# A change to a kernel

A Trainium2 kernel in raw Bass. Each change is traced through the code before it is run; then its result is given, and at the end why.

## The inputs

From the reference program:

~~~python
D_MODEL = 1024
BATCH = 1
SEQ = 256
DEPTH = 4
GRID_W = 64
CTX_LEN = 256
N_MIXERS = 3
N_A = (DEPTH + 2) // 3
N_B = (DEPTH + 1) // 3
N_C = DEPTH // 3
DA_HEADS = 8
DA_HEAD_DIM = D_MODEL // (2 * DA_HEADS)
Q_BLOCK = 128
RET_HEADS = 4
RET_QK_DIM = D_MODEL // RET_HEADS
RET_V_DIM = 2 * RET_QK_DIM
RET_CHUNK = 128
NA_HEADS = 16
NA_HEAD_DIM = D_MODEL // NA_HEADS
NA_KH = 8
NA_KW = 16
FFN_HIDDEN = -(-8 * D_MODEL // (3 * 256)) * 256
ROPE_BASE = 10000.0
EPS = 1e-6
F32 = jnp.float32
kernel_name = 'hybrid_diffattn_retention_natten_prefix_trunk'
_drawn_inputs = setup_inputs
def setup_inputs(seed: int = 0) -> dict:
    key = jax.random.key(seed)
    ks = jax.random.split(key, 24)
    D = D_MODEL
    def nrm(k, shape, s):
        return jax.random.normal(k, shape, F32) * s
    gamma0 = 1.0 - 2.0 ** (-5.0 - jnp.arange(RET_HEADS, dtype=F32))
    decay_base = jnp.log(gamma0) - jnp.log1p(-gamma0)
    ret_in_w = 2 * RET_HEADS * RET_QK_DIM + 2 * RET_HEADS * RET_V_DIM
    return {
        'x': nrm(ks[0], (BATCH, SEQ, D), 1.0),
        'c': nrm(ks[1], (BATCH, D), 1.0),
        'ctx': nrm(ks[2], (BATCH, CTX_LEN, D), 1.0),
        'c_ctx': nrm(ks[3], (D,), 1.0),
        'w_ada': nrm(ks[4], (DEPTH, D, 6 * D), 0.5 * D ** -0.5),
        'b_ada': nrm(ks[5], (DEPTH, 6 * D), 0.02),
        'norm_g': 1.0 + nrm(ks[6], (DEPTH, 2, D), 0.02),
        'ffn_in': nrm(ks[7], (DEPTH, D, 2 * FFN_HIDDEN), D ** -0.5),
        'ffn_out': nrm(ks[8], (DEPTH, FFN_HIDDEN, D), FFN_HIDDEN ** -0.5),
        'final_g': 1.0 + nrm(ks[9], (D,), 0.02),
        'da_w_qkv': nrm(ks[10], (N_A, D, 3 * D), D ** -0.5),
        'da_w_o': nrm(ks[11], (N_A, D, D), D ** -0.5),
        'da_lambda': nrm(ks[12], (N_A, 4, DA_HEAD_DIM), 0.1),
        'da_subln': 1.0 + nrm(ks[13], (N_A, 2 * DA_HEAD_DIM), 0.02),
        'ret_w_in': nrm(ks[14], (N_B, D, ret_in_w), D ** -0.5),
        'ret_w_o': nrm(ks[15], (N_B, RET_HEADS * RET_V_DIM, D), (RET_HEADS * RET_V_DIM) ** -0.5),
        'ret_decay': decay_base[None, None, :] + nrm(ks[16], (N_B, 2, RET_HEADS), 0.1),
        'na_w_qkv': nrm(ks[17], (N_C, D, 3 * D), D ** -0.5),
        'na_w_o': nrm(ks[18], (N_C, D, D), D ** -0.5),
        'na_rpb': nrm(ks[19], (N_C, NA_HEADS, 2 * NA_KH - 1, 2 * NA_KW - 1), 0.02),
    }
def setup_inputs(seed=0):
    import zlib
    import numpy as np
    out = dict(_drawn_inputs(seed))
    spreads = {}
    factors = {'norm_g': 3.697, 'final_g': 7.923, 'da_lambda': 4.369, 'da_subln': 7.722, 'na_rpb': 64.0}
    for name, (base, spread) in spreads.items():
        noise = np.random.default_rng([zlib.crc32(name.encode()), seed]).standard_normal(out[name].shape)
        drawn = base * np.exp(spread * noise) if base else spread * noise
        out[name] = __import__('jax').numpy.asarray(drawn.astype(out[name].dtype))
    for name, factor in factors.items():
        out[name] = (out[name] * factor).astype(out[name].dtype)
    return out
~~~

## The kernel

This version passes the check below. Parts that the changes do not touch are left out, as marked.

~~~python
import math
from contextlib import ExitStack
import numpy as np
import concourse.bass as bass
from concourse import mybir
F32 = mybir.dt.float32
F32R = mybir.dt.float32r
F16 = mybir.dt.float16
ALU = mybir.AluOpType
ACT = mybir.ActivationFunctionType
AX = mybir.AxisListType
P = 128
D = 1024
KT = D // P
SEQ = 256
CTX = 256
TOK = SEQ + CTX
DEPTH = 4
GRID_W = 64
ROWS = SEQ // GRID_W
# ... lines 21 to 62 left out
def shape_tables():
# ... lines 64 to 85 left out
    return {"da_rope": da_rope, "ret_rope": ret_rope, "ret_exp": ret_exp,
            "na_mask": np.concatenate([mask, mask], 0), "ident": np.eye(P, dtype=np.float32)}
class Links:
# ... lines 89 to 94 left out
    def loop(self, trips, per):
        return _LinkedLoop(self, trips, per)
class _LinkedLoop:
    def __init__(self, links, trips, per):
        self.links, self.trips, self.per = links, trips, per
        self.start = links.n
        self.loop = links.eng.Fori(0, trips)
    def __enter__(self):
        i = self.loop.__enter__()
        self.links.base, self.links.n = i * self.per + self.start, 0
        return i
    def __exit__(self, *error):
        if error[0] is None:
            assert self.links.n == self.per, self.links.n
        self.links.base, self.links.n = 0, self.start + self.trips * self.per
        return self.loop.__exit__(*error)
class Layer:
    def __init__(self, sem, li, first_unit):
        self.li, self.kind, self.par = li, KINDS[li], li % 2
        self.n, self.nf = first_unit, first_unit + MIXER_UNITS[self.kind]
        self.zq = li < DEPTH - 1
        self.W = TOK if self.zq else SEQ
        self.na = self.kind == 2
        self.da = sum(k == 0 for k in KINDS[:li])
        self.banks = 6 if self.zq else 4
        self.groups = (3 if self.zq else 2) * (2 if self.na else 1)
        self.first = (5 if self.kind != 1 else 6) if self.zq else KT
        self.half_done = sem(f"half_done_{li}")
        self.v_done = sem(f"v_done_{li}")
        self.v_act = sem(f"v_act_{li}")
        self.v_dve = sem(f"v_dve_{li}")
        self.s_done = sem(f"s_done_{li}")
        self.osq_ready = sem(f"osq_ready_{li}")
        self.oms_done = sem(f"oms_done_{li}")
        self.ors_ready = sem(f"ors_ready_{li}")
        self.y_ready = sem(f"y_ready_{li}")
        self.y_hi_ready = sem(f"y_hi_ready_{li}")
        self.y_lo_ready = sem(f"y_lo_ready_{li}")
        if self.kind == 1:
            self.darg_ready = sem(f"darg_ready_{li}")
            self.dexp_ready = sem(f"dexp_ready_{li}")
            self.rot_ready = sem(f"rot_ready_{li}")
            self.zcopy_ready = sem(f"zcopy_ready_{li}")
            self.sT_ready = sem(f"sT_ready_{li}")
            self.o_done = sem(f"o_done_{li}")
            self.silu_g = sem(f"silu_g_{li}")
            self.osum_step = sem(f"osum_step_{li}")
        else:
            self.qk_dve = sem(f"qk_dve_{li}")
            self.qk_act = sem(f"qk_act_{li}")
            self.negmax = sem(f"negmax_{li}")
            self.e_ready = sem(f"e_ready_{li}")
            self.a_ready = sem(f"a_ready_{li}")
            self.t_done = sem(f"t_done_{li}")
            self.aT_ready = sem(f"aT_ready_{li}")
            self.vst_ready = sem(f"vst_ready_{li}")
            self.pv_done = sem(f"pv_done_{li}")
        self.silu_ready = sem(f"silu_ready_{li}")
        self.u_free = sem(f"u_free_{li}")
        self.u_hi_ready = sem(f"u_hi_ready_{li}")
        self.u_lo_ready = sem(f"u_lo_ready_{li}")
        self.out_done = sem(f"out_done_{li}")
def ada_start(li):
    return ADA_MIXER if li == 0 else MOD * (li + 1)
def ada_last(li):
    return MOD * (li + 2) - ada_start(li) - sum(trips * per for trips, per in ADA_TRIPS)
def first_unit_of(c):
# ... lines 162 to 167 stand in the diff
    return (0, 1, 2, 4, 5, 3) if L.zq and not L.na else tuple(range(L.banks))
def trunk(nc, xT_in, cond_in, weights, ada_w, ada_b, gains, final_g, lam_in, subln_in, decay_in,
          rpb_in, da_rope_in, ret_rope_in, ret_exp_in, na_mask_in, ident_in, out, layers=DEPTH):
    with ExitStack() as ctx:
        def sb(name, shape, dt=F32, at=ctx):
            return at.enter_context(nc.sbuf_tensor(name, shape, dt))
        def sem(name):
            return ctx.enter_context(nc.semaphore(name))
        mod = sb("mod", [P, 2, MOD, 2])
        amp = sb("amp", [P, 2, 2, KT, 2])
        ada_sum = sb("ada_sum", [P, LOOPED, 2])
        bias_ada = sb("bias_ada", [P, DEPTH, MOD])
        gain = sb("gain", [P, DEPTH, 2, KT])
        gain_f = sb("gain_f", [P, KT])
        eps_c = sb("eps_c", [P, 1])
        one_c = sb("one_c", [P, 1])
        ones = sb("ones", [P, P])
        ident = sb("ident", [P, P])
        lam_sum = sb("lam_sum", [P, 2, 2])
        neg_lam = sb("neg_lam", [P, 2])
        subln = sb("subln", [P, 2])
        logit = sb("logit", [P, 2 * RET_HEADS])
        log_g = sb("log_g", [P, 2, RET_HEADS])
        lg_cur = sb("lg_cur", [P, 2])
        sb("before_weights", [P, 8])
        w_raw = sb("w_raw", [P, RING, D])
        w_hi = sb("w_hi", [P, RING, D], F32R)
        w_lo = sb("w_lo", [P, RING, D], F32R)
        xT = sb("xT", [P, KT, TOK])
        h_hi = sb("h_hi", [P, KT, TOK], F32R)
        h_lo = sb("h_lo", [P, KT, TOK], F32R)
        lnm = sb("lnm", [P, TOK])
        ssum_rstd = sb("ssum_rstd", [P, 2, TOK])
        ssum, rstd = ssum_rstd[:, 0, :], ssum_rstd[:, 1, :]
        tmp = sb("tmp", [P, 2, TOK])
        lg_t = ssum[:, 0:8 * RET_HEADS].rearrange("p (k a) -> p k a", k=4)
        with ExitStack() as s:
            u_hi = sb("u_hi", [P, JT, TOK], F32R, s)
            u_lo = sb("u_lo", [P, JT, TOK], F32R, s)
            ada_raw = sb("ada_raw", [P, ADA_RING, D], F32, s)
        with ExitStack() as s:
            sb("before_cond", [P, 2 * JT - 4, TOK], F32, s)
            cond_l = sb("cond_l", [P, 2, D], F32, s)
        with ExitStack() as s:
            ada_first = sb("ada_first", [P, 12, D], F32, s)
            sb("behind_values", [P, 4 * SEQ], F32, s)
            ada_rest = sb("ada_rest", [P, 8, D], F32, s)
            cond_0 = sb("cond_0", [P, 2, D], F32, s)
            dump_0 = sb("dump_0", [P, D], F32, s)
        with ExitStack() as s:
# ... lines 218 to 221 left out
            v_st = sb("v_st", [P, 4, P], F32, s)
            qT = sb("qT", [P, TOK], F32, s)
            kT = sb("kT", [P, TOK], F32, s)
            with ExitStack() as s2:
# ... lines 226 to 228 left out
                a_x = sb("a_x", [P, 2, TOK], F32, s2)
                a_z = sb("a_z", [P, 2, CTX], F32, s2)
                aT = sb("aT", [P, 3, TOK], F32, s2)
                d_st = sb("d_st", [P, 4, 8], F32, s2)
                rpb_rows = sb("rpb_rows", [NA_HEADS * 7, RPB_PAD], F32, s2)
            with ExitStack() as s2:
# ... lines 235 to 237 left out
                n_x = sb("n_x", [P, 2, 2, TOK], F32, s2)
                n_z = sb("n_z", [P, 2, 2, CTX], F32, s2)
                nT = sb("nT", [P, 2, 3, TOK], F32, s2)
# ... lines 241 to 251 left out
        rpb_skew = nc.dram_tensor("rpb_skew", (NA_HEADS * 7, GRID_W, RPB_PAD), F32, kind="Internal").ap()
        low_banks = ctx.enter_context(nc.psum_tensor("low_banks", [P, 4, TOK], F32))
        high_banks = ctx.enter_context(nc.psum_tensor("high_banks", [P, 4, TOK], F32))
        bank = [low_banks[:, b, :] for b in range(4)] + [high_banks[:, b, :] for b in range(4)]
# ... lines 256 to 259 left out
        hi_ready, lo_ready, unit_used = sem("hi_ready"), sem("lo_ready"), sem("unit_used")
# ... lines 261 to 285 left out
        for L in plan:
            apart += [KT - L.first, 4 if L.zq else 0]
# ... lines 288 to 300 left out
        def _(sp):
# ... lines 302 to 325 left out
            def ada_rest_load(g):
                a, s, slots = ADA_GROUPS[g]
                for j, slot in enumerate(slots):
                    ada_chunk(a + j, slot).then_inc(rest_loaded[s], 16)
            def ada_load(li, r, i, per):
                sp.wait_ge(ada_done, i * per + (r + ada_start(li) - 1))
                sp.dma_start(ada_raw[:, r % 2, :], ada_w[bass.ds(i * per + (r + ada_start(li)), 1)]
# ... lines 333 to 347 left out
            for dst, src in ((subln, subln_in), (ident, ident_in), (gain_f, final_g)):
                sp.dma_start(dst[:, :], src).then_inc(small_in, 16)
# ... lines 350 to 372 left out
            sp.wait_ge(plan[0].vst_ready, KT)
# ... lines 374 to 378 left out
            def bias_load(L, t, slot, reused):
# ... lines 380 to 382 left out
                for sub in range(2):
                    for qr in range(ROWS):
                        src = bass.AP(tensor=rpb_skew.tensor, offset=(ROWS - 1 - qr) * row + GRID_W - 1,
                                      ap=[[7 * row, NA_HEADS], [RPB_PAD - 1, GRID_W], [row, ROWS], [1, GRID_W]])
                        lo = GRID_W * (qr % 2)
                        dst = bias[lo:lo + GRID_W, slot, sub, qr // 2, :].rearrange("p (r k) -> p r k", k=GRID_W)
                        sp.dma_start(dst, src[bass.ds(t * 2 + sub, 1)].rearrange("a c r k -> (a c) r k"))\
                          .then_inc(bias_in[slot], 16)
            for L in plan:
                if L.na:
# ... lines 393 to 405 left out
                if L.li + 1 < layers:
# ... lines 407 to 413 left out
                    for trips, per in ADA_TRIPS:
                        with sp.Fori(0, trips) as i:
                            for j in range(RING):
                                loads(at + j, i, RING)
                                for k in range(j * per // RING, (j + 1) * per // RING):
                                    ada_load(L.li, r + k, i, per)
                        at += trips * RING
                        r += trips * per
                    per = ada_last(L.li) // 8
                    for k in range(8):
                        loads(at)
                        for j in range(per):
                            ada_load(L.li, r + k * per + j, 0, 0)
# ... lines 427 to 433 left out
        def _(pool):
# ... lines 435 to 438 left out
            with pool.Fori(0, (UN - KT) // RING) as i:
                for r in range(RING):
                    for j, part in enumerate(HALVES):
# ... lines 442 to 445 left out
        def _(pe):
            def mm(dst, lhsT, rhs, start, stop, **kw):
                return nc.tensor.matmul(dst, lhsT, rhs, start=start, stop=stop, **kw)
            def three(dst, stat, mov, start, stop, **kw):
                mm(dst, stat[0], mov[0], start, False, **kw)
                mm(dst, stat[0], mov[1], False, False, **kw)
                return mm(dst, stat[1], mov[0], False, stop, **kw)
# ... lines 453 to 459 left out
            def unit(n, slot, dst, src, W, k0=0, start=True, stop=True, tiles=range(KT), at=0):
                if tiles[0] < KT // 2:
                    first(n)
                for k in tiles:
                    if k == max(KT // 2, tiles[0]):
                        take(n)
                    last = three(dst[:, at:W], weight(slot, k * P, k * P + P),
                                 (src[0][:, k0 + k, at:W], src[1][:, k0 + k, at:W]),
                                 start and k == 0, stop and k == KT - 1)
                return last
            H = (h_hi, h_lo)
            def last_square_sum(q):
                pe.wait_ge(ssum_step[0], KT * (q + 1) - 1)
                b = bank[MS_BANKS[q % 2][0]][:, COLS[0]]
                mm(b, ones[:, :], ssum[:, COLS[0]], True, False)
                pe.wait_ge(sq_ready[0], KT * (q + 1))
                mm(b, ones[:, :], tmp[:, 1, COLS[0]], False, True).then_inc(ms_done[0], 1)
                pe.sem_inc(ssum_step[0], 1)
            def rows(slot, banks, c, tiles, q=None):
                for k in tiles:
                    if q is not None:
                        pe.wait_ge(h_ready[c], q * KT + k + 1)
                    for g, b in enumerate(banks):
# ... lines 483 to 504 left out
            def square_sum(q, c):
# ... lines 506 to 508 left out
                mm(bank[MS_BANKS[q % 2][c]][:, COLS[c]], ones[:, :], ssum[:, COLS[c]], True, True).then_inc(ms_done[c], 1)
            def value_blocks(L, slot, blocks, k, half=0):
                for tb in blocks:
                    last = three(bank[V_BANKS[half][tb]][:, :], tuple(t[:, k, tb * P:tb * P + P] for t in H),
# ... lines 513 to 516 left out
            def first_values(L):
                for k in range(KT):
# ... lines 519 to 522 left out
                    for c in range(2):
                        pe.wait_ge(h_full_ready[c], k + 1)
                        for half in (1, 0):
                            for tb in (2 * c, 2 * c + 1):
                                last = mm(bank[V_BANKS[half][tb]][:, :], h_full[:, k % 2, tb * P:tb * P + P],
                                          w_raw[:, (2 * s + half) % RING, k % 2 * 512:k % 2 * 512 + 512],
                                          k == 0, k == KT - 1)
                                if k == KT - 1 and (tb, half) != (3, 0):
                                    last.then_inc(L.v_done, 1)
                    if k % 2:
                        last.then_inc(unit_used, 2)
                    else:
                        last.then_inc(h_full_used, 1)
                for c in range(2):
                    pe.wait_ge(h_ready[c], KT)
                pe.wait_ge(L.v_act, 1)
            def first_square_sum():
                for i in range(WARM):
                    mm(bank[0][:, 0:P], ones[:, :], ones[:, :], True, True)
                for m in range(KT):
                    pe.wait_ge(sq_ready[0], m + 1)
                    for c in range(2):
                        last = mm(bank[MS_BANKS[0][c]][:, COLS[c]], ones[:, :], tmp[:, m % 2, COLS[c]], m == 0, m == KT - 1)
                        if m == KT - 1:
                            last.then_inc(ms_done[c], 1)
                    if m < KT - 1:
                        last.then_inc(ssum_step[0], 1)
                pe.sem_inc(ssum_step[0], 1)
            def values(L, q):
                for s in range(4):
                    for k in (2 * s, 2 * s + 1):
                        if k % 2 == 0:
                            first(L.n + s)
                        else:
                            take(L.n + s)
                        pe.wait_ge(h_ready[0], q * KT + k + 1)
                        value_blocks(L, L.n + s, (0, 1), k)
                        if k == KT // 2 + 1:
                            square_sum(q, 1)
                for s in range(4):
                    for k in (2 * s, 2 * s + 1):
                        pe.wait_ge(h_ready[1], q * KT + k + 1)
                        last = value_blocks(L, L.n + s, (2, 3), k)
                    last.then_inc(unit_used, 1)
                for s in range(4):
                    for k in (2 * s, 2 * s + 1):
                        if k % 2 == 0:
                            first(L.n + 4 + s)
                        else:
                            take(L.n + 4 + s)
                        last = value_blocks(L, L.n + s, range(4), k, 1)
                    last.then_inc(unit_used, 1)
                pe.wait_ge(L.v_act, 3)
            def attention(L):
                n = L.n + KT
# ... lines 578 to 618 stand in the diff
                    mm(bank[dst][:, 0:L.W], ones[:, :], tmp[:, 1, 0:L.W], True, True).then_inc(L.oms_done, 1)
                def score(j):
                    lo, hi = 64 * (j % 2), 64 * (j % 2) + 64
                    if j < 4:
                        qb = j // 2
                        last = mm(bank[j][:, :], qT[lo:hi, qb * P:qb * P + P], kT[lo:hi, :], True, True)
                    else:
                        for qb in range(2):
                            last = mm(bank[j][:, qb * CTX:qb * CTX + CTX],
                                      qT[lo:hi, SEQ + qb * P:SEQ + qb * P + P], kT[lo:hi, SEQ:TOK], True, True)
                    last.then_inc(L.s_done, 1)
                def copied():
                    pe.wait_ge(L.v_act, 4)
                    pe.wait_ge(L.v_dve, 4)
# ... lines 633 to 640 stand in the diff
                    if place >= 1:
# ... lines 642 to 650 stand in the diff
                        score(j)
                def tile_da(t, slot, place):
                    if place >= 2:
                        ahead = 0 if L.zq else Q_AHEAD
                        unit(t * 2 + n, slot, bank[6], H, L.W, tiles=range(ahead, KT)).then_inc(unit_used, 1)
                    elif place == 0:
                        unit(n, slot, bank[6], H, L.W).then_inc(unit_used, 1)
                        copied()
                    unit(t * 2 + (n + 1), slot + 1, bank[7], H, TOK).then_inc(unit_used, 1)
                    if place >= 1:
                        turn(t - 1)
                        if not L.zq and place >= 2:
                            pe.wait_ge(L.y_ready, t - 1)
                        weighted(t - 1, o_bank)
                    if place == 0:
                        pe.wait_ge(L.qk_dve, 1)
                        if L.zq:
                            pe.wait_ge(L.qk_act, 1)
                        unit(n + 2, slot + 2, bank[6], H, L.W).then_inc(unit_used, 1)
                    elif not L.zq:
                        pe.wait_ge(L.qk_dve, t * 2 + 1)
                        if place < 3:
                            unit(t * 2 + (n + 2), slot + 2, bank[6], H, L.W, tiles=range(Q_AHEAD))
                        else:
                            pe.wait_ge(L.y_lo_ready, OUT_AHEAD)
                            unit(L.n + 3 * KT, L.n + 3 * KT, bank[out_bank(L, 0)], (y_hi, y_lo), L.W, stop=False,
                                 tiles=range(OUT_AHEAD))
                    pe.wait_ge(L.qk_dve, t * 2 + 2)
                    pe.wait_ge(L.qk_act, (t + 1) * (1 + L.zq))
                    for j in score_order(L):
                        if j == o_bank and place >= 1:
                            pe.wait_ge(L.y_ready, t)
                        score(j)
                        if j == 1 and place >= 1:
                            mean_square(t - 1, ms_bank)
                if L.na:
                    tile_na(0, n, 0)
                    tile_na(1, n + 2, 1)
                    with pe.Fori(0, (KT - 2) // 2) as i:
                        for s in range(2):
                            tile_na(i * 2 + (2 + s), n + 2 * s, 2)
                else:
                    o_bank, ms_bank = da_banks(L)
                    tile_da(0, n, 0)
                    tile_da(1, n + 2, 1)
                    with pe.Fori(0, (KT - 4) // 2) as i:
                        for s in range(2):
                            tile_da(i * 2 + (2 + s), n + 2 * s, 2)
                    tile_da(KT - 2, n, 2)
                    tile_da(KT - 1, n + 2, 3)
                return lambda: turn(KT - 1), lambda: weighted(KT - 1, LAST_O), lambda: mean_square(KT - 1, LAST_MS)
            def project(L, q, last_turn, last_weighted, last_mean_square):
                e0 = KT * q
                if L.kind != 1:
                    n = L.n + 3 * KT
                    def part(s, tiles):
                        return unit(n + s, n + s, bank[out_bank(L, s)], (y_hi, y_lo), L.W, tiles=tiles,
                                    stop=KT - 1 in tiles)
                    if not L.na:
                        pe.wait_ge(L.ors_ready, KT - 1)
                    pe.wait_ge(L.y_lo_ready, KT - 2)
                    part(0, range(0 if L.zq else OUT_AHEAD, KT - 2))
# ... lines 713 to 719 left out
                    if not L.na:
# ... lines 721 to 729 left out
                    for s in range(L.first, KT):
                        unit(n + s, n + s, bank[out_bank(L, s)], (y_hi, y_lo), SEQ).then_inc(L.half_done, 1)
                    for s in range(L.first, KT):
                        pe.wait_ge(x_new[0], e0 + s + 1)
                        if s == L.first:
                            unit(n + s, n + s, bank[out_bank(L, s)], (y_hi, y_lo), TOK, at=SEQ, tiles=range(KT // 2))
                            square_sum(q, 0)
                        tiles = range(KT // 2 if s == L.first else 0, KT)
                        unit(n + s, n + s, bank[out_bank(L, s)], (y_hi, y_lo), TOK, at=SEQ, tiles=tiles)\
                            .then_inc(unit_used, 1)
                    if not L.zq:
                        last_square_sum(q)
                else:
# ... lines 743 to 745 left out
                    with pe.Fori(0, 3) as i:
                        for s in range(2):
                            pe.wait_ge(x_new[0], i * 2 + (e0 + s - 1))
                            u = 2 * s
                            unit(i * 4 + (n + u), n + u, bank[s], R, L.W, stop=False).then_inc(unit_used, 1)
                            for k in range(KT):
                                pe.wait_ge(L.y_lo_ready, KT + k + 1)
                                last = unit(i * 4 + (n + u + 1), n + u + 1, bank[s], R, L.W, KT, start=False, tiles=(k,))
                            last.then_inc(unit_used, 1)
                    n += 12
                    for s in range(2):
                        unit(n + 2 * s, n + 2 * s, bank[4 + s], R, SEQ, stop=False)
                        unit(n + 2 * s + 1, n + 2 * s + 1, bank[4 + s], R, SEQ, KT, start=False).then_inc(L.half_done, 1)
                    for s in range(2):
                        pe.wait_ge(x_new[0], e0 + 7 + s)
                        if s == 0:
                            unit(n, n, bank[4], R, TOK, stop=False, at=SEQ, tiles=range(KT // 2))
                            square_sum(q, 0)
                        unit(n + 2 * s, n + 2 * s, bank[4 + s], R, TOK, stop=False, at=SEQ,
                             tiles=range(0 if s else KT // 2, KT)).then_inc(unit_used, 1)
                        unit(n + 2 * s + 1, n + 2 * s + 1, bank[4 + s], R, TOK, KT, start=False, at=SEQ)                            .then_inc(unit_used, 1)
            def retention(L, q):
                def head(h, opens):
                    def head_unit(u, b, **kw):
                        unit(h * 12 + (L.n + u), L.n + u, bank[b], H, TOK, **kw).then_inc(unit_used, 1)
# ... lines 771 to 780 left out
                    for s in range(4):
                        for kk in range(2):
# ... lines 783 to 787 left out
                            for tb in range(4):
                                last = three(bank[4 + tb][:, :], tuple(t[:, k, tb * P:tb * P + P] for t in H),
# ... lines 790 to 795 left out
                    for kb in range(4):
                        dst, w = (bank[0][:, kb * SEQ:kb * SEQ + SEQ], SEQ) if kb < 2 else (bank[kb - 1][:, :], TOK)
                        for d in range(2):
                            last = mm(dst, rq[:, 2 + d, kb * P:kb * P + P], rq[:, d, 0:w], d == 0, d == 1)
                        if kb:
# ... lines 801 to 806 left out
                    for e in range(ET):
                        for j, kb in enumerate((2, 3, 0, 1)):
                            mov, w = (sT[:, 0, kb * SEQ:kb * SEQ + SEQ], SEQ) if kb < 2 else (sT[:, kb - 1, :], TOK)
                            last = mm(bank[4 + e][:, 0:w], rv[:, kb, e * P:e * P + P], mov, j == 0, j == 3)
                        last.then_inc(L.o_done, 1)
                    unit(h * 12 + (L.n + 10), L.n + 10, bank[2], H, TOK, tiles=range(3), stop=False)
                    pe.wait_ge(L.osum_step, h * (ET - 1) + (ET - 1))
                    mm(bank[1][:, :], ones[:, :], ssum[:, :], True, True).then_inc(L.oms_done, 1)
                    unit(h * 12 + (L.n + 10), L.n + 10, bank[2], H, TOK, tiles=range(3, KT)).then_inc(unit_used, 1)
# ... lines 816 to 820 left out
            def ffn(L, q):
                n, li = L.nf, L.li
                ada = li + 1 < layers
                def pair(at, slot, banks):
                    for g in range(2):
                        unit(at + g, slot + g, banks[g], H, L.W).then_inc(unit_used, 1)
                pe.wait_ge(L.u_free, 2)
                opening(n, q, L.zq)
# ... lines 829 to 837 left out
                for half in range(2):
# ... lines 839 to 841 left out
                    def step(n_at, slot, k_at, begin, signal):
                        first(n_at)
                        mov = {}
# ... lines 845 to 848 left out
                        for j, (kk, m) in enumerate(pairs):
# ... lines 850 to 853 left out
                            if m == 0:
                                pe.wait_ge(L.u_lo_ready, JT if half else k_at + (kk + 1))
                                mov[kk] = (moving(u_hi, k_at + kk, 0, L.W), moving(u_lo, k_at + kk, 0, L.W))
                            last = three(banks[m][:, 0:L.W], weight(slot, kk * 512 + m * P, kk * 512 + m * P + P),
                                         mov[kk], begin and kk == 0, True, skip_group_check=True)
# ... lines 859 to 861 left out
                    if half:
# ... lines 863 to 876 left out
                        if not L.zq:
# ... lines 878 to 912 left out
        def _(act):
# ... lines 914 to 916 left out
            def conv(c, i=0, stride=0):
# ... lines 918 to 923 left out
                for part in HALVES:
                    nc.scalar.activation(w_hi[:, r, part], w_raw[:, r, part], ACT.Copy).then_inc(hi_ready, 1)
# ... lines 926 to 934 left out
            def square(e, m, W, slot):
                act.wait_ge(x_new[0], e)
                src = xT[:, m, 0:W] if isinstance(m, int) else xT[:, bass.ds(m, 1), 0:W].rearrange("p a n -> p (a n)")
                nc.scalar.activation(tmp[:, slot, 0:W], src, ACT.Square).then_inc(sq_ready[0], 1)
# ... lines 939 to 941 left out
            def rsqrt(W, src, count, ready, at=0):
                own(nc.scalar.activation(lnm[:, at:W], src, ACT.Ln, bias=eps_c[:, 0:1], scale=1.0 / count))
# ... lines 944 to 1010 left out
            def first_values(L):
# ... lines 1012 to 1014 left out
                            act.wait_ge(unit_used, m - 1)
                        else:
                            act.wait_ge(h_full_used, m // 2)
                    for c in range(2):
                        act.wait_ge(norm_t[c], m + 1)
                        nc.scalar.activation(h_full[:, m % 2, COLS[c]], tmp[:, m % 2, COLS[c]], ACT.Identity,
                                             bias=mod[:, 0, m, c:c + 1]).then_inc(h_full_ready[c], 1)
                        high(0, L, m, c)
                conv(KT)
                conv(KT + 1)
                for e, (half, tb) in enumerate(((1, 0), (0, 0), (1, 2), (0, 2))):
                    act.wait_ge(L.v_done, 2 * e + 1)
                    nc.scalar.activation(v_all[:, tb, half * 512:half * 512 + 512], bank[V_BANKS[half][tb]][:, :], ACT.Copy)\
                        .then_inc(L.v_act, 1)
                conv(KT + 2)
                conv(KT + 3)
            def values(L):
                for i in range(2):
                    for s in range(3):
                        conv(L.n + AHEAD + 4 * i + s)
                    for tb in (0, 2):
                        act.wait_ge(L.v_done, i * 3 + (tb + 1))
                        nc.scalar.activation(v_all[:, tb, i * 512:i * 512 + 512], bank[V_BANKS[i][tb]][:, :], ACT.Copy)\
                            .then_inc(L.v_act, 1)
                    conv(L.n + AHEAD + 4 * i + 3)
            def attention(L):
                n = L.n + KT
                def exps(t, places):
                    for p in places:
                        j = score_order(L)[p]
                        sub = j % 2
                        st = n_st if L.na else d_st
                        act.wait_ge(L.negmax, t * L.banks + (p + 1))
                        if j < 4:
                            dst = (n_x if L.na else e_x)[:, j // 2, sub, :]
                            col = 4 * sub + j // 2
                            last = nc.scalar.activation(dst, bank[j][:, :], ACT.Exp, bias=st[:, 0, col:col + 1],
                                                        accum_out=st[:, 1, col:col + 1])
                        else:
                            for qb in range(2):
                                dst = (n_z if L.na else e_z)[:, sub, qb, :]
                                col = 4 * sub + 2 + qb
                                last = nc.scalar.activation(dst, bank[j][:, qb * CTX:qb * CTX + CTX], ACT.Exp,
                                                            bias=st[:, 0, col:col + 1],
                                                            accum_out=st[:, 1, col:col + 1])
                        last.then_inc(L.e_ready, 1)
                def value_rows(t):
                    act.wait_ge(L.v_dve, 4)
# ... lines 1063 to 1075 stand in the diff
                def high(t, o_bank, ms_bank, between=None):
                    act.wait_ge(L.pv_done, t + 1)
                    o = bank[o_bank][:, 0:L.W]
                    y = y_hi[:, bass.ds(t, 1), 0:L.W].rearrange("p a n -> p (a n)")
                    if L.na:
                        nc.scalar.activation(y, o, ACT.Copy).then_inc(L.y_hi_ready, 1)
                    else:
                        nc.scalar.activation(tmp[:, 1, 0:L.W], o, ACT.Square).then_inc(L.osq_ready, 1)
                        act.wait_ge(L.oms_done, t + 1)
                        rsqrt(L.W, bank[ms_bank][:, 0:L.W], 2 * DA_DIM, L.ors_ready)
                        if between is not None:
                            between()
                        act.wait_ge(L.y_ready, t + 1)
                        nc.scalar.activation(y, tmp[:, 0, 0:L.W], ACT.Copy).then_inc(L.y_hi_ready, 1)
                def tile_na(t, c, i, place):
                    if place:
                        exps(t - 1, range(L.banks))
                        value_rows(t - 1)
                    act.wait_ge(unit_used, t * 2 + (n + 1))
                    nc.scalar.activation(qT[:, :], bank[6][:, :], ACT.Copy, scale=NA_DIM ** -0.5)\
                        .then_inc(L.qk_act, 1)
                    if place:
                        turned(t - 1)
                        ahead(c, i)
                        high(t - 1, 6, 7)
                    else:
                        ahead(c)
                def tile_da(t, c, i, place):
                    if place:
                        if L.li == 0 and place == 1:
                            act.wait_ge(ada_done, 18)
                        exps(t - 1, range(1 if place >= 2 else 0, L.banks))
                        value_rows(t - 1)
                    if L.zq:
                        act.wait_ge(unit_used, t * 2 + (n + 1))
                        nc.scalar.activation(qT[:, SEQ:TOK], bank[6][:, SEQ:TOK], ACT.Copy, scale=DA_DIM ** -0.5)\
                            .then_inc(L.qk_act, 1)
                    act.wait_ge(unit_used, t * 2 + (n + 2))
                    nc.scalar.activation(kT[:, SEQ:TOK], bank[7][:, SEQ:TOK], ACT.Copy).then_inc(L.qk_act, 1)
                    if place:
                        turned(t - 1)
                    ahead(c, i)
                    if place:
                        high(t - 1, *da_banks(L), lambda: exps(t, (0,)))
                if L.na:
                    tile_na(0, n, 0, 0)
                    tile_na(1, n + 2, 0, 1)
                    with act.Fori(0, (KT - 2) // 2) as i:
# ... lines 1124 to 1166 left out
            def retention(L):
                with own.loop(RET_HEADS, 1) as h:
# ... lines 1169 to 1176 left out
                    for u in range(4):
                        act.wait_ge(unit_used, h * 12 + (L.n + u + 1))
                        nc.scalar.activation(rq[:, u, SEQ:TOK], bank[u][:, SEQ:TOK], ACT.Copy)\
# ... lines 1180 to 1182 left out
                    for tb in (0, 2):
                        act.wait_ge(L.v_done, h * 3 + (tb + 1))
                        nc.scalar.activation(rv[:, tb, :], bank[4 + tb][:, :], ACT.Copy).then_inc(L.v_act, 1)
# ... lines 1186 to 1198 left out
                    def high(e):
                        act.wait_ge(L.y_ready, h * ET + (ET + e + 1))
                        nc.scalar.activation(ry_hi[:, bass.ds(h * ET + e, 1), :].rearrange("p a n -> p (a n)"),
                                             tmp[:, e % 2, :], ACT.Copy).then_inc(L.y_hi_ready, 1)
# ... lines 1203 to 1213 left out
            def ffn(L, e0):
# ... lines 1215 to 1219 left out
                with act.Fori(0, JT // 2) as i:
                    for s in range(2):
# ... lines 1222 to 1226 left out
                        nc.scalar.activation(u_hi[:, bass.ds(i * 2 + s, 1), 0:L.W].rearrange("p a n -> p (a n)"),
                                             tmp[:, s, 0:L.W], ACT.Copy).then_inc(L.u_hi_ready, 1)
# ... lines 1229 to 1235 left out
                if not L.zq:
# ... lines 1237 to 1257 left out
            for L in plan:
# ... lines 1259 to 1277 left out
                if not L.zq:
# ... lines 1279 to 1288 left out
        def _(dve):
# ... lines 1290 to 1351 left out
            turn = [0]
            def rest_products(count):
                for p in range(turn[0], turn[0] + count):
# ... lines 1355 to 1371 left out
                turn[0] += count
# ... lines 1373 to 1382 left out
            def stream_residual(L, which, src, m, c):
                x = row_part(m, c)
                return V.scalar_tensor_tensor(out=x, in0=src[:, COLS[c]], scalar=gate_of(L, which, m, c), in1=x,
                                              op0=ALU.mult, op1=ALU.add)
            def residual(L, which, src, m, W):
                for c in range(W // SEQ):
                    last = stream_residual(L, which, src, m, c)
# ... lines 1390 to 1523 left out
            def first_values(L):
# ... lines 1525 to 1541 left out
                for e, (half, tb) in enumerate(((1, 1), (0, 1), (1, 3), (0, 3))):
# ... lines 1543 to 1558 left out
            def rotate(src, dst, table):
                for quarter in range(4):
                    a, b = 32 * quarter, 32 * (quarter ^ 1)
                    last = V.tensor_tensor(out=rot[a:a + 32, :], in0=src[b:b + 32, :],
                                           in1=da_rope[b:b + 32, table + 1, :], op=ALU.mult)
                own(last)
                own(V.tensor_tensor(out=src, in0=src, in1=da_rope[:, table, :], op=ALU.mult))
                return V.tensor_tensor(out=dst, in0=src, in1=rot[:, :], op=ALU.add)
            def attention(L, e0):
                n = L.n + KT
                st = n_st if L.na else d_st
                def maxima(t, slot, places):
                    for p in places:
                        j = score_order(L)[p]
                        sub = j % 2
                        dve.wait_ge(L.s_done, t * L.banks + (p + 1))
                        if j < 4:
                            if L.na:
                                own(V.tensor_tensor(out=bank[j][:, 0:SEQ], in0=bank[j][:, 0:SEQ],
                                                    in1=bias[:, slot, sub, j // 2, :], op=ALU.add))
                            col = 4 * sub + j // 2
                            last = V.tensor_reduce(out=st[:, 0, col:col + 1], in_=bank[j][:, :], axis=AX.X, op=ALU.max,
                                                   negate=True)
                        else:
                            last = V.tensor_reduce(out=st[:, 0, 4 * sub + 2:4 * sub + 4],
# ... lines 1584 to 1586 left out
                def weights_(t):
                    dve.wait_ge(L.e_ready, t * L.banks + L.banks)
                    cols = 4 if L.zq else 2
                    grp = [st[:, k, :].rearrange("p (s c) -> p s c", s=2)[:, :, 0:cols] for k in range(3)]
                    own(V.reciprocal(grp[2], grp[1]))
                    if L.na:
                        for sub in range(2):
                            for qb in range(4):
                                x = n_x[:, qb, sub, :] if qb < 2 else n_z[:, sub, qb - 2, :]
                                last = V.tensor_scalar(x, x, st[:, 2, 4 * sub + qb:4 * sub + qb + 1], None, ALU.mult)
                    else:
                        own(V.tensor_scalar(st[:, 3, 0:cols], st[:, 2, 4:4 + cols], neg_lam[:, L.da:L.da + 1], None,
                                            ALU.mult))
                        parts = [(a_x[:, qb, :], e_x[:, qb, 0, :], e_x[:, qb, 1, :]) if qb < 2 else
                                 (a_z[:, qb - 2, :], e_z[:, 0, qb - 2, :], e_z[:, 1, qb - 2, :])
                                 for qb in range(cols)]
                        for qb, (a, x0, x1) in enumerate(parts):
                            ins = V.tensor_scalar(a, x0, st[:, 2, qb:qb + 1], None, ALU.mult)
                            if qb == cols - 1:
                                own(ins)
                        for qb, (a, x0, x1) in enumerate(parts):
                            last = V.scalar_tensor_tensor(out=a, in0=x1, scalar=st[:, 3, qb:qb + 1], in1=a,
                                                          op0=ALU.mult, op1=ALU.add)
                    last.then_inc(L.a_ready, 1)
# ... lines 1611 to 1615 left out
                def low(t, o_bank):
                    dve.wait_ge(L.y_hi_ready, t + 1)
                    V.tensor_tensor(out=row(y_lo, t, L.W), in0=bank[o_bank][:, 0:L.W] if L.na else tmp[:, 0, 0:L.W],
# ... lines 1619 to 1627 left out
                def tile_na(t, place, slot):
                    if place:
# ... lines 1630 to 1632 left out
                    if place:
                        low(t - 1, 6)
                def tile_da(t, place, extra=(0, 0, 0)):
                    if place:
# ... lines 1637 to 1639 left out
                    if L.zq:
                        dve.wait_ge(L.qk_act, t * 2 + 1)
                    rotate(bank[6][:, 0:SEQ], qT[:, 0:SEQ], 0).then_inc(L.qk_dve, 1)
                    rest_products(extra[1])
                    dve.wait_ge(L.qk_act, t * (1 + L.zq) + (1 + L.zq))
# ... lines 1645 to 1648 left out
                    if place:
                        subnorm(t - 1, da_banks(L)[0])
                    maxima(t, 0, range(2, L.banks))
                    if place:
                        low(t - 1, da_banks(L)[0])
                if L.na:
# ... lines 1655 to 1702 left out
            def retention(L):
                with own.loop(RET_HEADS, 5 + ET) as h:
# ... lines 1705 to 1712 left out
                    for x in range(2):
# ... lines 1714 to 1716 left out
                        for j, (b, tab) in enumerate(((0, 0), (1, 1), (0, 1), (1, 0))):
# ... lines 1718 to 1764 left out
            def ffn(L, e0):
# ... lines 1766 to 1771 left out
                def ada_units(i, r0, per, first, count):
                    for k in range(first, first + count):
                        r = r0 + k
                        dve.wait_ge(ada_loaded[r % 2], i * (8 * per) + 16 * ((ada_start(li) - ADA_MIXER + r) // 2 + 1))
                        ada_product(k - first, ada_raw[:, r % 2, :], cond_p, dump)
                        dve.wait_ge(ada_done, i * per + (r + 1 + ada_start(li)))
                    ada_sums(i * per + (at + r0 + first), i * per + (ada_start(li) + r0 + first), count)
                def hidden(i, j0, r0, per):
                    for s in range(2):
# ... lines 1781 to 1784 left out
                        if per and s == 0:
                            ada_units(i, r0, per, 0, per // 2)
# ... lines 1787 to 1789 left out
                        if per and s == 0:
                            ada_units(i, r0, per, per // 2, per // 2)
                if ada:
                    j0, r0 = 0, 0
                    for trips, per in ADA_TRIPS:
                        with own.loop(trips, per + 2 if per else 0) as i:
                            hidden(i, j0, r0, per)
                        j0 += 2 * trips
                        r0 += trips * per
# ... lines 1799 to 1806 left out
                for half in range(1 if L.zq else 2):
# ... lines 1808 to 1833 left out
            def constants():
# ... lines 1835 to 1838 left out
                for j, li in enumerate(da_layers):
# ... lines 1840 to 1847 left out
            for L in plan:
# ... lines 1849 to 1863 left out
                if not L.zq:
# ... lines 1865 to 1933 left out
    W = SEQ if layers == DEPTH else TOK
# ... lines 1935 to 1939 left out
~~~

## The check

Each version is built for the chip and then run in the instruction-level simulator with its race detector on. The run must end, and the outputs must be finite and agree with the reference within bounds. A version can fail by a data race, a semaphore race, a deadlock, NaN or inf, wrong values, a read of memory that it has not written, or a refusal by the build. The simulator fills memory that was never written with NaN and refuses most reads of bytes that still belong to an earlier tile.

## Change 1, to the kernel above

~~~diff
--- before.py
+++ after.py
@@ -162,6 +162,8 @@
     return c // 2 + 4 * (c % 2) if c < KT else c
 def out_bank(L, m):
     return ((7, 6) if L.zq else (6, 7))[m] if m < 2 else OUT_REST[m - 2]
+def turned_bank(g, sub):
+    return (1, 4, 5)[g] if sub else g
 def da_banks(L):
     return (3, 7) if L.zq else (LAST_O, LAST_MS)
 def score_order(L):
@@ -578,41 +580,39 @@
                 subs = 2 if L.na else 1
                 per = L.groups // subs
                 order = [g for g in range(1, per)] + [0]
-                def transposes(t, sub):
-                    for p, g in enumerate(order):
-                        if sub == 1:
-                            pe.wait_ge(L.aT_ready, t * L.groups + (p + 1))
-                        for c in range(4):
-                            kb, qb = (c // 2, c % 2) if g == 0 else (g + 1, c) if L.zq else (2 + c // 2, c % 2)
-                            src = n_x[:, qb % 2, sub, :] if L.na else a_x[:, qb % 2, :]
-                            if qb >= 2:
-                                src = n_z[:, sub, qb - 2, :] if L.na else a_z[:, qb - 2, :]
-                                kb -= 2
-                            last = nc.tensor.transpose(bank[g][:, c * P:c * P + P], src[:, kb * P:kb * P + P],
-                                                       ident[:, :])
-                        last.then_inc(L.t_done, 1)
-                def values_product(t, sub, dst):
-                    lo, hi = (64 * sub, 64 * sub + 64) if L.na else (0, P)
+                def transposes(t, g, sub):
+                    if sub and g == 0:
+                        pe.wait_ge(L.aT_ready, t * L.groups + 1)
+                    for c in range(4):
+                        kb, qb = (c // 2, c % 2) if g == 0 else (g + 1, c) if L.zq else (2 + c // 2, c % 2)
+                        src = n_x[:, qb % 2, sub, :] if L.na else a_x[:, qb % 2, :]
+                        if qb >= 2:
+                            src = n_z[:, sub, qb - 2, :] if L.na else a_z[:, qb - 2, :]
+                            kb -= 2
+                        last = nc.tensor.transpose(bank[turned_bank(g, sub)][:, c * P:c * P + P], src[:, kb * P:kb * P + P],
+                                                   ident[:, :])
+                    last.then_inc(L.t_done, 1)
+                def turn(t):
+                    pe.wait_ge(L.a_ready, t + 1)
+                    for g in order:
+                        for sub in range(subs):
+                            transposes(t, g, sub)
+                def weighted(t, dst):
+                    pe.wait_ge(L.vst_ready, t + 1)
                     copies = 0
                     for j, kb in enumerate((2, 3, 0, 1)):
                         if kb >= 2 and L.zq:
                             g, a, w = kb - 1, 0, TOK
                         else:
                             g, a, w = kb // 2, (kb % 2) * SEQ, SEQ
-                        if order.index(g) == copies:
-                            copies += 1
-                            pe.wait_ge(L.aT_ready, t * L.groups + (per * sub + copies))
-                        mov = (nT[:, sub, g, a:a + w] if L.na else aT[:, g, a:a + w])
-                        last = mm(bank[dst][lo:hi, 0:w], v_st[:, kb, lo:hi], mov, j == 0, j == 3)
-                    return last
-                def turn(t):
-                    pe.wait_ge(L.a_ready, t + 1)
-                    for sub in range(subs):
-                        transposes(t, sub)
-                def weighted(t, dst):
-                    pe.wait_ge(L.vst_ready, t + 1)
-                    for sub in range(subs):
-                        last = values_product(t, sub, dst)
+                        fresh = order.index(g) == copies
+                        copies += fresh
+                        for sub in range(subs):
+                            lo, hi = (64 * sub, 64 * sub + 64) if L.na else (0, P)
+                            if fresh:
+                                pe.wait_ge(L.aT_ready, t * L.groups + (subs * (copies - 1) + sub + 1))
+                            mov = (nT[:, sub, g, a:a + w] if L.na else aT[:, g, a:a + w])
+                            last = mm(bank[dst][lo:hi, 0:w], v_st[:, kb, lo:hi], mov, j == 0, j == 3)
                     last.then_inc(L.pv_done, 1)
                 def mean_square(t, dst):
                     pe.wait_ge(L.osq_ready, t + 1)
@@ -633,8 +633,7 @@
                 def tile_na(t, slot, place):
                     if place >= 2:
                         pe.wait_ge(L.y_lo_ready, t - 1)
-                    if place != 1:
-                        unit(t * 2 + n, slot, bank[6], H, L.W).then_inc(unit_used, 1)
+                    unit(t * 2 + n, slot, bank[6], H, L.W).then_inc(unit_used, 1)
                     if place == 0:
                         copied()
                     unit(t * 2 + (n + 1), slot + 1, bank[7], H, TOK).then_inc(unit_used, 1)
@@ -642,9 +641,6 @@
                         pe.wait_ge(L.qk_act, t + 1)
                         turn(t - 1)
                         weighted(t - 1, 6)
-                    if place == 0:
-                        pe.wait_ge(L.qk_act, 1)
-                        unit(n + 2, slot + 2, bank[6], H, L.W).then_inc(unit_used, 1)
                     pe.wait_ge(L.qk_dve, t + 1)
                     pe.wait_ge(L.qk_act, t + 1)
                     for j in range(L.banks):
@@ -1063,13 +1059,13 @@
                     nc.scalar.activation(v_st[:, :, :], v_all[:, :, bass.ds(t * P, P)], ACT.Copy)\
                         .then_inc(L.vst_ready, 1)
                 def turned(t):
-                    per = L.groups // (2 if L.na else 1)
-                    order = [g for g in range(1, per)] + [0]
+                    subs = 2 if L.na else 1
+                    order = [g for g in range(1, L.groups // subs)] + [0]
                     for p in range(L.groups):
-                        g = order[p % per]
+                        g, sub = order[p // subs], p % subs
                         act.wait_ge(L.t_done, t * L.groups + (p + 1))
-                        dst = nT[:, p // per, g, :] if L.na else aT[:, g, :]
-                        nc.scalar.activation(dst, bank[g][:, :], ACT.Copy).then_inc(L.aT_ready, 1)
+                        dst = nT[:, sub, g, :] if L.na else aT[:, g, :]
+                        nc.scalar.activation(dst, bank[turned_bank(g, sub)][:, :], ACT.Copy).then_inc(L.aT_ready, 1)
                 def ahead(c, i=0):
                     conv(c + AHEAD, i, 4)
                     conv(c + AHEAD + 1, i, 4)
~~~

### Trace

1. The diff, hunk by hunk.
 - `turned_bank(g, sub)` is new. Sub 0 maps to banks 0, 1, 2, and sub 1 maps g = 0, 1, 2 to banks 1, 4, 5.
 - `transposes`, `turn` and `weighted` on the PE go from sub-outer to g-outer. They touch the `turned_bank` banks, `t_done`, `aT_ready`, `nT`/`aT` and the output bank `dst`.
 - `tile_na` makes its bank 6 unit in every place.
 - `tile_na` place 0 loses its early unit n + 2 and the `qk_act` wait before it.
 - ACT `turned` takes the new order and the new source banks.

2. Which layers run this? Kinds repeat 0, 1, 2, so layer 2 is the neighbourhood layer (`L.na`). It has `zq` true, `banks` 6, `groups` 6, `subs` 2, `per` 3 and `order` [1, 2, 0]. For the differential layers `subs` is 1, so `turned_bank(g, 0)` is g and the wait is t * groups + copies, as before. With `zq` false, `order` is [1, 0] and the waits are 1 and 2. Those layers keep their behaviour.

3. Do `t_done` and the ACT copies pair up? The PE issues (g, sub, bank) as (1,0,1), (1,1,4), (2,0,2), (2,1,5), (0,0,0), (0,1,1). ACT takes `order[p // subs], p % subs` for p = 0..5, which gives the same six in the same order. Each copy waits for its own `t_done` count, so the pairing is exact.

4. Bank 1 is used twice in one turn. Before (0,1) the PE runs `pe.wait_ge(L.aT_ready, t * L.groups + 1)`, and count 1 is the copy out of bank 1 for (1,0). The reuse is ordered.

5. Banks 4 and 5 held the context scores of the tile. `maxima` reduces them and `exps` reads them. `weights_` waits for `e_ready` of t * 6 + 6 before `a_ready`, and `turn` waits for `a_ready`. The transposes into 4 and 5 come after every reader of the scores.

6. `weighted`, by hand at t = 0. kb 2: g 1, fresh, copies 1, waits 1 and 2. kb 3: g 2, fresh, waits 3 and 4. kb 0: g 0, fresh, waits 5 and 6. kb 1: not fresh. Each product reads an `nT` block that its own wait covers. At t = 3 the base is 18 and the waits run 19 to 24. After a full `weighted` all six copies have landed, so the next `score(j)` into banks 0..5 is safe. `pv_done` sits on the last matmul of sub 1, and the Trainium skill's TensorE page says matmuls complete in program order.

7. Interleaved groups in `bank[dst]`: sub 0 writes partitions 0-63 and sub 1 writes 64-127, each with `start` at j = 0. The Trainium skill's PSUM page makes a zero region the bank times the quadrants written, so sub 1's start clears quadrants 2 and 3 only and sub 0's partial sum survives. Whether the builder has its own check on two open groups in one bank cannot be seen; the regions are disjoint.

8. The moved unit. Tile 0 now makes n into bank 6 and n + 1 into bank 7. Tile 1 makes n + 2 and n + 3, so `unit_used` climbs in the same order. The lost wait was `pe.wait_ge(L.qk_act, 1)`, protecting ACT's read of bank 6 into `qT`. Tile 0 still executes `pe.wait_ge(L.qk_act, t + 1)` before its scores, ahead of tile 1's unit. That closes it.
 Can ACT stall? At tile 1 it runs `exps(0)` first, and scores(0) no longer sit behind anything new. It then waits for `unit_used` n + 3, which the PE issues without waiting for those exps. The body of `conv` is left out; the units it could need before reuse, n and n + 1, are still issued in tile 0.

9. Where does `weighted` write? In the loop, `weighted(t - 1, 6)` uses bank 6, which no transpose uses. The first product waits for `aT_ready` 1 only, and that suffices because bank 6 holds nothing pending. The last tile differs: `lambda: weighted(KT - 1, LAST_O)`. Is `LAST_O` among the transposed banks?

10. The constant is on a left-out line, so it has to be bounded from printed ones.
 - Before the change both subs transposed into 0, 1, 2, and the first product into `LAST_O` was issued after aT count 1 with later copies unread. A passing kernel therefore cannot have it at 0 or 2, and bank 1 was reused by sub 1, so it is excluded too.
 - `da_banks` returns `(LAST_O, LAST_MS)` for the layer without `zq`. There banks 6 and 7 take the q and k units of every tile, and `out_bank(L, 0)` is 6, so a live o bank does not fit there.
 - That leaves 3, 4 or 5.
 - In `tile_da`, a score into `o_bank` waits for `y_ready` t. A separate line serves only the layer without `zq`: `if not L.zq and place >= 2: pe.wait_ge(L.y_ready, t - 1)` just before `weighted`. With `LAST_O` 3, score 3 of the previous tile would already have waited for that value. The line suggests that `o_bank` lies outside scores 0..3.
 So likely `LAST_O` is 4 or 5, the two banks that layer leaves free.

11. Run the last tile of layer 2, t = 7, base 42. `turn(7)` puts (1,1) in bank 4 and (2,1) in bank 5. Its one inner wait is `aT_ready` 43, the copy out of bank 1. `weighted(7, LAST_O)` then starts with kb 2, sub 0, waits for 43 again, and issues `mm(bank[LAST_O][0:64, 0:512], ..., start)`.
 - With `LAST_O` 4, ACT's copy of bank 4 is count 44, not awaited until the second product. The first product overwrites partitions 0-63 while ACT may be reading them.
 - With `LAST_O` 5, that copy is count 46. Products under waits 43, 44 and 45 all write bank 5 before it.
 In the old code the same early start was harmless, because transposes stayed in 0..2.

12. Could something else order that write? `vst_ready` 8 comes from `value_rows(7)`, and the only printed call of it, in `tile_na`, runs before `turned` on ACT. `project` lines 713 to 719, which call the last turn and product, are left out. The printed waits around them, on `y_lo_ready` KT - 2, concern tile 5. No printed increment after `turned(7)` is awaited before the first product. The PE write and ACT read share bank and quadrants 0 and 1, which the PSUM page names a collision whatever the columns.

13. Weighing. The loop tiles, the moved unit and the copy order hold. The fault met first is the last neighbourhood tile: its product overwrites a transposed block in bank 4 or 5 that ACT has not been shown to have copied. It would be met as an unordered PE write against an ACT read, ahead of any wrong value that follows. What remains open is the inferred `LAST_O` and the hidden lines of `project`. The forecast is a data race.

Verdict before the run: it fails with a data race (chance of passing: 17 in 100).

### Result

The version failed with a data race.

~~~text
PsumBankConflict: PSUM bank conflict (core 0): PE WRITE(high_banks) and the earlier Activation READ(high_banks) both use PSUM bank 4, partitions 0-31, and nothing orders them: the earlier instruction is Activation instruction #1141 and engine PE is only synchronized with Activation instructions through #1140.
Prior Instruction I-11170 : ACT Activation wait:S[t_done_2]>=44 out=[dt.float32@nT_set+2048:[[3072, 128], [1, 512]]] in=[dt.float32@high_banks_set:[[2048, 128], [1, 512]], 0, 1, 0] func=ActivationFunctionType.Copy  update:S[aT_ready_2]++1
Current Instruction I-6360 :  PE Matmult wait:S[aT_ready_2]>=43 out=[dt.float32@high_banks_set:[[2048, 64], [1, 512]]] in=[dt.float32@nT_set+512:[[3072, 128], [1, 512]], dt.float32@v_st_set+256:[[512, 128], [1, 64]]] start_tensor_calc=True stop_tensor_calc=False tile_size=(128, 64) tile_position=(0, 0) 
~~~

## Trying a fix

Step 11 found it, in its bank 4 case: Activation #1141, the copy after `t_done_2` 44, is unordered with PE's start matmul, which waits only for `aT_ready_2` 43. Waiting for `subs * copies` supplies 44 and leaves the bank map and g-outer order unchanged.

~~~diff
--- before.py
+++ after.py
@@ -611,5 +611,5 @@
                             lo, hi = (64 * sub, 64 * sub + 64) if L.na else (0, P)
                             if fresh:
-                                pe.wait_ge(L.aT_ready, t * L.groups + (subs * (copies - 1) + sub + 1))
+                                pe.wait_ge(L.aT_ready, t * L.groups + subs * copies)
                             mov = (nT[:, sub, g, a:a + w] if L.na else aT[:, g, a:a + w])
                             last = mm(bank[dst][lo:hi, 0:w], v_st[:, kb, lo:hi], mov, j == 0, j == 3)
~~~

At t = 7 the first product waits for 44, so the bank 4 copy has ended before it is overwritten; the waits then read 44, 46, 48. All six transposes are issued before `weighted`, so no deadlock follows, and with `subs` 1 the counts are unchanged. The remaining risk is a hidden early projection group that likely avoids banks 4 and 5, but whose line is left out. Chance of passing: 86 in 100.

The patched version passed the check.

The run confirms the changed count: the build accepted it and no second fault showed; the patched version was not run on a chip. The patch cures the fault and keeps the change's bank map, loop order and moved unit. It gives up one overlap: sub 0's product of a fresh group now also waits for sub 1's copy, even in loop tiles whose destination is bank 6. Moving bank 4 out of `turned_bank` is another place to mend, if the left-out lines leave a bank free. The forecast's remark on the early projection group guessed at such lines.

## Why change 1 failed

The deciding rule is the one of the Trainium skill's PSUM page: engines must be kept apart per bank and quadrant, whatever bytes each touches. Before change 1 `bank[g]` kept every transpose in banks 0 to 2, away from `LAST_O`, so no open copy read the bank that the last product wrote. By that page a matmul overlapping a ScalarE read raises `PSUM_COLLISION` and spoils the read, so a chip is exposed to harm; this was not run.

The trace in hindsight. Step 11 decided it, by the first of its two cases. Three details beside it are false. Step 10 says that the old first product was issued after aT count 1, and step 11 speaks of "the same early start". The old `transposes` for sub 1 waited for counts 1, 2 and 3 within `turn`, so by then PE had seen count 3 and only the three sub 1 copies, out of banks 1, 2 and 0, were still open. The exclusion of banks 0 to 2 holds all the same. Step 12 calls the `value_rows` call in `tile_na` the only printed one, but `tile_da` prints another, also ahead of `turned`.

Step 10 rested on a left-out constant and narrowed it to "`LAST_O` is 4 or 5"; the message's bank number settles 4. Step 12 relied on left-out lines of `project`; the result confirms that nothing there orders the pair. Step 7's doubt about a builder check on two open groups in one bank is settled as far as the build goes: the patched version keeps both groups, and the build accepted them.

To carry over. When transposes or other intermediates move to new PSUM banks, compare those banks with every destination that later products take, the peeled last tile's included, and check that some wait at or before the first product counts the copy out of that very bank and not only the copy of its own operand.
